# A change to a kernel

A Trainium2 kernel in raw Bass. Each change is traced through the code before it is run; then its result is given, and at the end why.

## The inputs

From the reference program:

~~~python
D_MODEL = 1024
BATCH = 1
SEQ = 128
DEPTH = 2
DEC_BATCH = 1
DEC_SEQ = 256
PAST_LEN = 128
GRID_W = 64
N_MIXERS = 2
N_RWKV_LAYERS = (DEPTH + 1) // 2
N_NA_LAYERS = DEPTH // 2
HEAD_DIM = 64
N_HEADS = D_MODEL // HEAD_DIM
DECAY_LORA = 64
ICLR_LORA = 64
GATE_LORA = 128
WIN_ROWS = 8
WIN_COLS = 16
N_GROUPS = 4
EXPERTS_PER_GROUP = 4
N_EXPERTS = N_GROUPS * EXPERTS_PER_GROUP
TOP_K_IN_GROUP = 2
D_EXPERT = 256
N_MOD = 6
NORM_EPS = 1e-6
GN_EPS = 64e-5
ATTN_BLOCK = 128
kernel_name = 'bidir_rwkv7_natten_hmoe_step'
~~~

## The kernel

This version passes the check below. Parts that the changes do not touch are left out, as marked.

~~~python
from contextlib import ExitStack
import numpy as np
import concourse.bass as bass
from concourse import mybir
F32 = mybir.dt.float32
BF16 = mybir.dt.bfloat16
I32 = mybir.dt.int32
ALU = mybir.AluOpType
ACT = mybir.ActivationFunctionType
AX = mybir.AxisListType
P = 128
D = 1024
DC = D // P
CTX, LAT = 128, 256
T = CTX + LAT
NT = T // P
H, HD = 16, 64
NS = 6
PIECE = 2048
NE, DE = 16, 256
# ... lines 21 to 31 left out
EPS, GN_EPS = 1e-6, 64e-5
GRID, ROWS = 64, LAT // 64
WIN_C = 16
BIG = 1e30
V_NMIX, V_NFFN, V_FIN, V_C, V_CCTX, V_MU, V_KK, V_KA, V_RK = 0, 16, 32, 40, 48, 56, 104, 112, 120
# ... lines 37 to 39 left out
S_Y, S_PF, S_PB, S_AF, S_AB, S_R, S_K, S_V, S_NKK = range(9)
# ... lines 41 to 43 left out
    same = (s[:, None] // HD) == (s[None, :] // HD)
# ... lines 45 to 86 left out
class Kernel:
    def __init__(self, nc, a, ctx):
# ... lines 89 to 93 left out
        sb = self.sb
        self.slab = sb("slab", [P, NSLAB, SLAB])
        self.ring = sb("ring", [P, NS, PIECE])
        self.ws = sb("ws", [P, 2 * 4864])
        self.ident = sb("ident", [P, P])
        self.mean = sb("mean", [P, P])
        self.vec = sb("vec", [P, NV])
# ... lines 101 to 106 stand in the diff
        self.ep0 = sb("ep0", [P, 2, DC, NT])
        self.epe = sb("epe", [P, 2, DC, NT])
        self.headsum = sb("headsum", [P, DC, H])
        self.causal = sb("causal", [P, 2, 2, P], BF16)
        self.level = sb("level", [P, 2, len(LEVELS), HD], BF16)
        self.lower = sb("lower", [P, 256])
        self.ones16 = self.slab[:, S_NKK, 0:88].bitcast(BF16)
        spare = self.slab[:, S_K:S_NKK + 1, DC * T:SLAB].bitcast(I32)
# ... lines 115 to 117 left out
        self.psum = ctx.enter_context(nc.psum_tensor("psum", [P, 8, 512], F32))
        self.side = [self.slab[:, i, D:D + PIECE] for i in (S_PB, S_AF, S_K, S_V, S_NKK, S_PF)]
        self.side_in = nc.alloc_semaphore(name="side_in")
        self.ring_in = [nc.alloc_semaphore(name=f"ring_in{i}") for i in range(NS)]
        self.phase_sems = []
        self.ada_in = [nc.alloc_semaphore(name=f"ada_in{i}") for i in range(4)]
    def sb(self, name, shape, dt=F32):
        return self.ctx.enter_context(self.nc.sbuf_tensor(name, shape, dt))
    def sem(self, name):
        self.phase_sems.append(self.nc.alloc_semaphore(name=name))
        return self.phase_sems[-1]
    def block(self):
        def run(body):
            with self.nc.Block() as block:
                body(block)
            self.nc.clear_and_free_semaphores(self.phase_sems)
            self.nc.all_engine_barrier()
            self.phase_sems = []
        return run
    def act3(self, s):
        return self.slab[:, s, 0:DC * T].rearrange("p (c t) -> p c t", c=DC)
# ... lines 139 to 146 left out
    def whole(src, parts=DC):
# ... lines 148 to 184 left out
def load_piece(k, eng, n, first=0):
    if n >= len(k.plan) or k.plan[n] is None:
        return
    slot, before = n % NS, n - NS
    while before >= first and k.plan[before] is None and before not in k.used:
        before -= NS
    if before >= first and before in k.used:
        sem, value = k.used[before]
        eng.wait_ge(sem, value)
    for dst, src in k.plan[n](slot):
        eng.dma_start(dst, src).then_inc(k.ring_in[slot], 16)
def load_side(k, eng, layer, pieces):
    for i in pieces:
        name, e = (("moe_w1", "moe_w3", "moe_w2")[i // 2], PAIR[SIDE][i % 2])
        eng.dma_start(k.side[i], k.a[name][layer][e].rearrange("(p c) n -> p (c n)", p=P)).then_inc(k.side_in, 16)
def take_piece(k, eng, n):
    eng.wait_ge(k.ring_in[n % NS], k.arrival[n])
    return k.ring[:, n % NS, :]
def prefetch(k, eng, first, last):
    for n in range(first + NS, last + NS):
        load_piece(k, eng, n, first)
def piece_cols(w):
    return w.rearrange("p (c n) -> p c n", c=DC)
def load_tokens(k, eng, dst, sem):
    eng.dma_start(dst[:, 0, :], k.a["x_prompt"][0]).then_inc(sem, 16)
    eng.dma_start(dst[:, 1:NT, :], k.a["x_sample"][0].rearrange("(n p) d -> p n d", p=P)).then_inc(sem, 16)
def phase_inputs(k):
# ... lines 212 to 214 left out
    sig_c, masks_in = k.sem("sig_c"), k.sem("masks_in")
# ... lines 216 to 222 left out
    def _(block):
        @block.sync
        def _(sp):
            sp.dma_start(k.ident[:], a["c_ident"]).then_inc(consts_in, 16)
            rvecs = [("norm_mix", 0, 16), ("norm_ffn", 16, 16), ("final_norm", 32, 8), ("c", 40, 8), ("c_ctx", 48, 8),
                     ("rwkv_mu", 56, 48), ("rwkv_k_k", 104, 8), ("rwkv_k_a", 112, 8), ("rwkv_r_k", 120, 8)]
            for n, at, m in rvecs:
                sp.dma_start(rows[0][at:at + m, :], flat(a[n])).then_inc(vec_in, 16)
            for n, at, m in (("rwkv_w0", 0, 16), ("rwkv_a0", 16, 16), ("rwkv_lnx_g", 32, 8), ("rwkv_lnx_b", 40, 8)):
                sp.dma_start(rows[1][at:at + m, :], flat(a[n])).then_inc(vec_in, 16)
            sp.dma_start(rows[2], flat(a["ada_b"])).then_inc(vec_in, 16)
            for n in range(pieces):
                load_piece(k, sp, n)
        @block.scalar
        def _(act):
            load_tokens(k, act, xt, x_in)
            act.dma_start(k.mean[:], a["c_mean"]).then_inc(masks_in, 16)
# ... lines 240 to 245 left out
            c2 = k.vec[:, V_C:V_C + 16].rearrange("p (s c) -> p c s", s=2)
            nc.scalar.activation(k.silu_c[:, :, 0:1], c2[:, :, 1:2], ACT.Silu).then_inc(sig_c, 1)
            nc.scalar.activation(k.silu_c[:, :, 1:2], c2[:, :, 0:1], ACT.Silu).then_inc(sig_c, 1)
            act.wait_ge(x_t, 4)
            nc.scalar.copy(x3[:, 4:8, :], k.psum[:, 4:8, 0:T]).then_inc(x_half, 1)
# ... lines 251 to 256 stand in the diff
        @block.tensor
        def _(pe):
            pe.wait_ge(consts_in, 16)
            pe.wait_ge(vec_in, 16 * 14)
            at = 0
            for r in rows:
                n = r.shape[0]
                last = nc.tensor.transpose(vp[:, at:at + n], r, k.ident[0:n, 0:n])
                at += n
# ... lines 266 to 274 left out
        def _(dve):
            dve.wait_ge(vec_t, 1)
            nc.vector.tensor_copy(k.vec[:], vp).then_inc(vec_ok, 1)
            dve.wait_ge(vec_ok, 1)
            nc.vector.tensor_scalar(k.omka[:], k.vec[:, V_KA:V_KA + 8], -1.0, 1.0, ALU.mult, ALU.add).then_inc(x_half, 1)
            dve.wait_ge(x_t, 8)
            nc.vector.tensor_copy(x3[:, 0:4, :], k.psum[:, 0:4, 0:T]).then_inc(x_half, 1)
def flat(ap):
    names = "abcdef"[:len(ap.shape)]
    s = " ".join(names)
# ... lines 285 to 290 stand in the diff
    k.taken += DC
# ... lines 292 to 297 stand in the diff
        def _(pe):
            for c in range(DC):
                w = take_piece(k, pe, first + c)
                for g in range(4):
                    last = nc.tensor.matmul(k.psum[32 * g:32 * g + 32, 0, :], k.silu_c[:, c, :], w[:, 512 * g:512 * g + 512],
# ... lines 303 to 384 stand in the diff
    k.taken += 14
    mixed = k.sem("mixed")
    proj, read_out = k.sem("proj"), k.sem("proj_read")
    step = k.sem("shift_step")
    h, dx = k.act3(S_PF), k.act3(S_PB)
    mix = [k.act3(S_AF), k.act3(S_AB)]
    r3, k3, v3 = k.act3(S_R), k.act3(S_K), k.tok3(S_V)
    t1, t2 = k.ws[:, 0:T], k.ws[:, T:2 * T]
    zeros, zero_ok, zero_out = k.slab[:, S_NKK, 0:512], k.sem("zero_ok"), k.sem("zero_out")
# ... lines 394 to 397 left out
    def _(block):
        @block.vector
        def _(dve):
            n = 0
            for t0, t1_ in ((0, CTX), (CTX, T)):
                nc.vector.tensor_tensor(dx[:, :, t0 + 1:t1_ - 1], h[:, :, t0:t1_ - 2], h[:, :, t0 + 2:t1_], ALU.add).then_inc(step, 1)
                nc.vector.tensor_copy(dx[:, :, t0:t0 + 1], h[:, :, t0 + 1:t0 + 2]).then_inc(step, 1)
# ... lines 405 to 417 left out
        def _(pe):
# ... lines 419 to 443 left out
            for j in range(4):
                w = piece_cols(take_piece(k, pe, first + 10 + j))
# ... lines 446 to 452 left out
                    last.then_inc(proj, 1)
                    o += 1
# ... lines 455 to 460 stand in the diff
            nc.gpsimd.memset(zeros, 0.0).then_inc(zero_ok, 1)
        @block.scalar
        def _(act):
# ... lines 464 to 469 left out
            nc.scalar.activation(t1, bank(0)[:, 0:T], ACT.Tanh).then_inc(read_out, 1)
# ... lines 471 to 475 left out
            for dst in (r3, k3):
                for c in range(DC):
                    act.wait_ge(proj, o + 1)
                    nc.scalar.copy(dst[:, c, :], bank(o)[:, 0:T]).then_inc(read_out, 1)
# ... lines 480 to 486 left out
def phase_rwkv_rates(k):
    nc = k.nc
    first = k.taken
# ... lines 490 to 495 left out
    t1, t2 = k.ws[:, 0:T], k.ws[:, T:2 * T]
    reset = k.ws[:, 768:768 + NT * (P + 1)]
    cast = k.ws[0:H, 1160:1160 + D].rearrange("h (c p) -> h c p", c=DC)
    norm2, norm, inverse = (k.ws[0:H, 2200 + T * i:2200 + T * i + T] for i in range(3))
    mid = [k.ws[:, 3356 + 24 * d:3356 + 24 * d + 24] for d in range(2)]
    state = k.ws[0:HD, 3410:3410 + 2 * D]
    k3, kk, sq = k.act3(S_K), k.act3(S_NKK), k.act3(S_AF)
# ... lines 503 to 506 left out
    def _(block):
# ... lines 508 to 542 left out
        def _(sp):
            sp.dma_start(reset, k.a["c_reset"]).then_inc(consts2, 16)
            sp.dma_start(k.ws[0:H, 1160:1160 + D], k.a["c_headcast"]).then_inc(consts2, 16)
            sp.dma_start(state.rearrange("i (e h j) -> i e h j", e=2, h=H),
                         k.a["state_rwkv"][0, 0].rearrange("e h i j -> i e h j")).then_inc(state_in, 16)
            for i in range(4):
                load_ada(k, sp, i)
            prefetch(k, sp, first, first + 1)
        @block.scalar
        def _(act):
# ... lines 553 to 564 left out
            for d in range(2):
                dst = k.act3((S_AF, S_AB)[d])
                for c in range(DC):
                    act.wait_ge(z_done, 16 + 8 * d + c + 1)
                    nc.scalar.activation(dst[:, c, :], z_bank(d, c), ACT.Sigmoid,
                                         bias=k.vec[:, V_A0 + 8 * d + c:V_A0 + 8 * d + c + 1]).then_inc(z_read, 1)
# ... lines 571 to 609 left out
ADA = [(0, j) for j in range(4, 12)] + [(1, j) for j in range(12)]
ADA_SLOTS = (5, 0, 1, 2)
def load_ada(k, eng, i):
    n, half = divmod(i, 2)
    layer, j = ADA[n]
    src = k.a["ada_w"][layer].rearrange("(c p) n -> p c n", p=P)[:, 4 * half:4 * half + 4, 512 * j:512 * j + 512]
    eng.dma_start(k.ring[:, ADA_SLOTS[i % 4], :].rearrange("p (c n) -> p c n", c=4), src).then_inc(k.ada_in[i % 4], 16)
def phase_scan(k):
# ... lines 618 to 634 left out
    def at(step, q, per, local):
# ... lines 636 to 639 left out
        step, q = (step, q + 1) if q < 3 else (step + 1, 0)
# ... lines 641 to 644 left out
    class Dir:
        def __init__(self, d):
# ... lines 647 to 691 left out
    def _(block):
# ... lines 693 to 878 left out
        def _(act):
            def exps(d, q, n, odd, which):
# ... lines 881 to 884 left out
                for i in which:
                    dst, sign = ((ar[:, :, 0, :], -1), (ar[:, :, 1, :], -1), (kb[:, 0, :, :], 1))[i]
# ... lines 887 to 905 left out
            def mod_copy(r):
                for n, o in blocks(r):
                    layer, j = ADA[n]
# ... lines 909 to 950 left out
        def _(dve):
# ... lines 952 to 977 left out
            def masked(r, d, i):
# ... lines 979 to 981 left out
                dst = (b.ab, b.ak)[i].rearrange("p e c g t -> p (e c) g t")
# ... lines 983 to 1053 left out
            bias = k.vec[:, V_ADAB + 16:V_ADAB + 96].unsqueeze(2).to_broadcast([P, 80, 2])
# ... lines 1055 to 1117 left out
        def _(sp):
# ... lines 1119 to 1151 left out
            for step, q in ROUNDS:
# ... lines 1153 to 1160 left out
                if step == 0:
                    for d, b in enumerate(D2):
                        sp.wait_ge(s_copied[d], q + 1)
                        dst = new[d][4 * q:4 * q + 4].rearrange("(c e) i j -> e i c j", e=2)
                        for e in range(2):
                            sp.dma_start(dst[e], b.s_ctx[64 * e:64 * e + 64]).then_inc(s_out[d], 16)
# ... lines 1167 to 1171 left out
def residual(k, dve, x, c, acc, gate_at, sem):
    for s, (t0, t1) in enumerate(((0, CTX), (CTX, T))):
        k.nc.vector.scalar_tensor_tensor(x[:, c, t0:t1], acc[:, t0:t1], k.mod[:, gate_at + c, s:s + 1], x[:, c, t0:t1],
                                         ALU.mult, ALU.add).then_inc(sem, 1)
def phase_rwkv_out(k):
    nc = k.nc
    first = k.taken
    k.taken += 13
    names = ("block_in", "cast_in", "x_in2", "rates_sum", "bonus_a", "bonus_b", "bonus_t", "mean_done", "less_mean", "y_squared",
             "var_done", "var_eps", "var_root", "rstd_ok", "bonus_done", "bonus_read", "vt_done", "bonus_ok", "rs_done", "y_scaled",
             "y_affine", "y_bonus", "g_done", "y_gated", "x_turned", "x_read", "o_done", "o_read", "omka2_ok")
    (block_in, cast_in, x_in, rates_sum, bonus_a, bonus_b, bonus_t, mean_done, less_mean, y_squared, var_done, var_eps, var_root,
     rstd_ok, bonus_done, bonus_read, vt_done, bonus_ok, rs_done, y_scaled, y_affine, y_bonus, g_done, y_gated, x_turned, x_read,
     o_done, o_read, omka2_ok) = (k.sem("post_" + n) for n in names)
    ones = k.ws[:, 0:P]
    cast = k.ws[0:H, 1160:1160 + D].rearrange("h (c p) -> h c p", c=DC)
# ... lines 1188 to 1193 stand in the diff
        @block.tensor
        def _(pe):
            pe.wait_ge(block_in, 16)
# ... lines 1197 to 1216 left out
            for c in range(DC):
                if c >= 2:
                    pe.wait_ge(x_read, c - 1)
# ... lines 1220 to 1227 left out
            for c in range(DC):
# ... lines 1229 to 1232 left out
                nc.tensor.matmul(k.psum[:, c % 2, 0:T], cast[:, c, :], rstd, start=True, stop=True).then_inc(rs_done, 1)
                if c >= 2:
                    pe.wait_ge(y_gated, c - 1)
                nc.tensor.matmul(k.psum[:, (7, 2)[c % 2], 0:T], g2[:, P * c:P * c + P], k.sgate[:], start=True, stop=True).then_inc(g_done, 1)
            k.used[first] = (g_done, 8)
            for o in range(DC):
                if o % 2 == 0:
                    w = piece_cols(take_piece(k, pe, first + 1 + o // 2))
                if o < 2:
                    pe.wait_ge(bonus_ok, 8)
                else:
                    pe.wait_ge(o_read, 2 * (o - 1))
                for c in range(DC):
                    pe.wait_ge(y_gated, c + 1)
                    last = nc.tensor.matmul(k.psum[:, 5 + o % 2, 0:T], w[:, c, P * (o % 2):P * (o % 2) + P], y[:, c, :],
# ... lines 1248 to 1264 stand in the diff
                act.wait_ge(less_mean, c + 1)
                nc.scalar.activation(sq[:, c, :], y[:, c, :], ACT.Square).then_inc(y_squared, 1)
                act.wait_ge(bonus_done, c + 1)
# ... lines 1268 to 1270 left out
            nc.scalar.activation(root, var, ACT.Sqrt).then_inc(var_root, 1)
            for c in range(DC):
                act.wait_ge(x_turned, c + 1)
                nc.scalar.copy(x[:, c, :], k.psum[:, 3 + c % 2, 0:T]).then_inc(x_read, 1)
            for c in range(DC):
# ... lines 1276 to 1281 stand in the diff
            dve.wait_ge(omka2_ok, 1)
            for c in range(DC):
                dve.wait_ge(mean_done, c + 1)
                nc.vector.scalar_tensor_tensor(y[:, c, :], k.psum[:, c % 2, 0:T], -1.0 / HD, y[:, c, :], ALU.mult, ALU.add).then_inc(less_mean, 1)
                dve.wait_ge(rates_sum, c // 2 + 1)
                nc.vector.tensor_scalar(tb[:, c, :], tb[:, c, :], k.vec[:, V_KA + c:V_KA + c + 1], omka2[:, c:c + 1],
# ... lines 1288 to 1291 left out
                nc.vector.scalar_tensor_tensor(tb[:, c, :], r3[:, c, :], k.vec[:, V_RK + c:V_RK + c + 1], tb[:, c, :],
# ... lines 1293 to 1300 left out
            nc.vector.reciprocal(rstd, root).then_inc(rstd_ok, 1)
            for c in range(DC + 1):
# ... lines 1303 to 1305 left out
                if c:
                    b = c - 1
                    dve.wait_ge(y_affine, b + 1)
                    nc.vector.tensor_tensor(y[:, b, :], y[:, b, :], af[:, b, :], ALU.add).then_inc(y_bonus, 1)
                    dve.wait_ge(g_done, b + 1)
# ... lines 1311 to 1319 stand in the diff
    for n, lo, hi in (("grp", 0, 4), ("exp", 4, 20)):
        eng.dma_start(w[:, :, lo:hi], a["moe_w_" + n][layer].rearrange("(c p) n -> p c n", p=P)).then_inc(sem, 16)
        eng.dma_start(bias[:, lo:hi], a["moe_b_" + n][layer].partition_broadcast(P)).then_inc(sem, 16)
    eng.dma_start(k.ws[:, 180:192], a["c_order"]).then_inc(sem, 16)
    eng.dma_start(k.ws[:, 1024:1024 + P + 2 * NT + THRESHOLDS + 2 * PAIRS], a["c_count"]).then_inc(sem, 16)
def phase_router(k, layer, h_slab):
# ... lines 1326 to 1328 left out
    logit_done, step, exps, rows_turned, rows_read, rows_out, chosen, ranked, placed, listed = (
        k.sem(f"router{layer}_{n}") for n in names)
    h, rows = k.act3(h_slab), k.tok3(S_R)
    w = k.ws[:, 0:DC * 20].rearrange("p (c n) -> p c n", c=DC)
    bias, order = k.ws[:, 160:180], k.ws[:, 180:192].rearrange("p (n j) -> p n j", n=NT)
# ... lines 1334 to 1337 left out
    at = [192]
# ... lines 1339 to 1349 left out
    at[0] = 1200
    pick = buf(2, NT, NE)
    rank, high, blk, pos, part = (buf(NT, NE) for _ in range(5))
    over, over_sum, over_at, flags = buf(NE), buf(NE), buf(NE), buf(OVER, NE)
# ... lines 1354 to 1362 left out
    def _(block):
        @block.sync
        def _(sp):
            load_side(k, sp, layer, range(5, 6))
            for n in range(NT):
                sp.wait_ge(rows_read, 2 * n + 2)
                sp.dma_start(a["h_rows"][P * n:P * n + P, :], rows[:, n, :]).then_inc(rows_out, 16)
            sp.wait_ge(rows_out, 16 * NT)
# ... lines 1371 to 1399 left out
        def _(act):
            for i in range(2 * NT):
                act.wait_ge(rows_turned, i + 1)
                nc.scalar.copy(rows[:, i // 2, :].rearrange("t (c p) -> t p c", c=DC)[:, 64 * (i % 2):64 * (i % 2) + 64, :],
                               k.psum[:, 3 + i % 4, :].rearrange("t (p c) -> t p c", c=DC)).then_inc(rows_read, 1)
            act.wait_ge(step, 3)
            nc.scalar.activation(gexp, rel, ACT.Exp).then_inc(exps, 1)
            act.wait_ge(step, SECOND)
            nc.scalar.activation(e2, m2, ACT.Exp).then_inc(exps, 1)
        @block.gpsimd
        def _(pool):
            nc.gpsimd.memset(ones, 1.0).then_inc(chosen, 1)
        @block.vector
        def _(dve):
# ... lines 1414 to 1446 left out
            total = k.psum[:, 7, 3 * NE:4 * NE]
# ... lines 1448 to 1494 left out
def phase_moe(k, layer):
    nc, a = k.nc, k.a
    first = k.taken
# ... lines 1498 to 1533 left out
    def _(block):
        @block.tensor
        def _(pe):
# ... lines 1537 to 1559 left out
            def flip(s):
# ... lines 1561 to 1564 left out
                for f in range(2):
                    at = 256 * (s % 2) + P * f
# ... lines 1567 to 1591 left out
        def _(sp):
            prefetch(k, sp, first, first + len(ringed))
# ... lines 1594 to 1653 left out
        def _(dve):
            for s in range(PAIRS):
# ... lines 1656 to 1665 left out
                nc.vector.tensor_copy(turned_hid[s % 2].rearrange("q (f s) -> q f s", f=2)[:, :, 0:n],
                                      k.psum[:, 4, 256 * (s % 2):256 * (s % 2) + 256].rearrange("q (f s) -> q f s", f=2)[:, :, 0:n]).then_inc(flip_ok, 1)
                dve.wait_ge(y_done, 2 * s + 2)
# ... lines 1669 to 1680 stand in the diff
        @block.sync
        def _(sp):
            for n in range(NT):
                for i in range(2):
                    sp.dma_start(got[i][:, n, :], a["y_rows"][T * i + P * n:T * i + P * n + P, :]).then_inc(fetched[n], 16)
        @block.tensor
        def _(pe):
            for n in range(NT):
                pe.wait_ge(summed, n + 1)
                for c in range(DC):
# ... lines 1691 to 1696 stand in the diff
                dve.wait_ge(fetched[n], 32)
                nc.vector.tensor_scalar(got[0][:, n, :], got[0][:, n, :], weight[:, 0, n:n + 1], None, ALU.mult).then_inc(weighed, 1)
                dve.wait_ge(weighed, n + 1)
                nc.vector.scalar_tensor_tensor(got[1][:, n, :], got[1][:, n, :], weight[:, 1, n:n + 1], got[0][:, n, :],
                                               ALU.mult, ALU.add).then_inc(summed, 1)
# ... lines 1702 to 1707 stand in the diff
    k.taken += 12
    proj, read_out, kt_done, kt_ok, stored = (k.sem("qkv_" + n) for n in ("done", "read", "kt_done", "kt_ok", "stored"))
    padded, rpb_in, pad_out, cap_in, bias_in, capped = (
# ... lines 1711 to 1713 left out
    h, q3, k3, v3 = k.act3(S_Y), k.act3(S_PF), k.act3(S_PB), k.tok3(S_V)
# ... lines 1715 to 1719 left out
    bias = slabs[:, 0:H * 6 * GRID].rearrange("p (h e n) -> p h e n", h=H, e=6)
# ... lines 1721 to 1725 left out
    def _(block):
# ... lines 1727 to 1753 left out
        def _(sp):
            sp.dma_start(k_tok, a["cache_na_k"][0, 0].rearrange("t h d -> t (h d)")).then_inc(ctx_in, 16)
            sp.dma_start(v_tok, a["cache_na_v"][0, 0].rearrange("t h d -> t (h d)")).then_inc(ctx_in, 16)
            prefetch(k, sp, first, first + 12)
            sp.wait_ge(kt_ok, 1)
            sp.dma_start(a["new_k"][0, 0].rearrange("t h d -> t (h d)"), new_k).then_inc(stored, 16)
            sp.wait_ge(read_out, 28)
            sp.dma_start(a["new_v"][0, 0].rearrange("t h d -> t (h d)"), v3[:, 0, :]).then_inc(stored, 16)
            sp.wait_ge(stored, 32)
        @block.scalar
        def _(act):
# ... lines 1765 to 1770 left out
            for half in range(2):
                for e in range(6):
                    row = e + 5 - half
                    src = bass.AP(tensor=a["scratch"].tensor, offset=row * P, ap=[[1, GRID], [15 * P, H], [1, GRID]])
                    act.dma_start(bias[64 * half:64 * half + 64, :, e, :], src).then_inc(bias_in, 16)
            for o in range(28):
                act.wait_ge(proj, o + 1)
                if o < 8:
                    nc.scalar.mul(q3[:, o, CTX:T].rearrange("p (r n) -> p r n", n=GRID),
                                  bank(o)[:, CTX:T].rearrange("p (r n) -> p r n", n=GRID)[:, :, ::-1], HD ** -0.5).then_inc(q_lat, 1)
                    nc.scalar.mul(q3[:, o, 0:CTX], bank(o)[:, 0:CTX], HD ** -0.5).then_inc(read_out, 1)
# ... lines 1782 to 1787 left out
        def _(dve):
            nc.vector.memset(k.ws[0:H, 1024:1024 + 15 * P], 0.0).then_inc(padded, 1)
            dve.wait_ge(kt_done, 1)
            nc.vector.tensor_copy(new_k.rearrange("p (b n) -> p b n", b=2), k.psum[:, 6:8, :]).then_inc(kt_ok, 1)
            dve.wait_ge(bias_in, 192)
            dve.wait_ge(cap_in, 16)
            for g in range(4):
                part = bias[:, 4 * g:4 * g + 4].rearrange("p h e n -> p (h e) n")
                nc.vector.tensor_tensor(part, part, cap.unsqueeze(1).to_broadcast([P, 24, GRID]), ALU.min).then_inc(capped, 1)
            dve.wait_ge(kc_done, 1)
            nc.vector.tensor_copy(kc.rearrange("p c t -> p (c t)").rearrange("p (b n) -> p b n", b=2), k.psum[:, 6:8, :]).then_inc(kc_ok, 1)
def phase_attention(k):
# ... lines 1800 to 1804 left out
    bias = slabs[:, 0:H * 6 * GRID].rearrange("p (h n) -> p h n", h=H)
    v_ctx = k.slab[:, S_NKK, D:2 * D]
    kc = k.slab[:, S_NKK, 2 * D:3 * D].rearrange("p (c t) -> p c t", c=DC)
    LK = LAT + CTX
    UNITS = [(0, 0), (1, 0), (0, 1), (1, 1)]
    CTX_TOP, SELF_TOP = (0, 2, 4, 5), (1, 3)
    EXPS = 2 * len(UNITS) + 2
    def probs(c, e, t):
        at = 1792 * (c % 3) + LK * (2 * e + t)
        return k.ws[:, at:at + LK]
    def probs_ctx(c, e):
        at = 1792 * (c % 3) + 4 * LK + CTX * e
        return k.ws[:, at:at + CTX]
    PT, LAG = 3 * 1792, 2
    def turned(c, e, j):
        at = PT + 1792 * (c % 2) + (1024 * e + 256 * j)
        return k.ws[:, at:at + 256]
    def turned_ctx(c, e):
        at = PT + 1792 * (c % 2) + 768 + 128 * e
# ... lines 1824 to 1830 left out
    def _(block):
# ... lines 1832 to 1892 left out
        def _(pool):
            for c in range(DC):
                pool.wait_ge(sum_ok, 2 * c + 2)
                inverse = stats(c, 26, 6)
                for e in range(2):
                    for t in range(2):
                        p = probs(c, e, t)
                        nc.gpsimd.tensor_scalar(p, p, inverse[:, 2 * t + e:2 * t + e + 1], None, ALU.mult).then_inc(p_ok, 1)
                    if e == 0:
                        for h in range(2):
                            p = probs_ctx(c, h)
                            nc.gpsimd.tensor_scalar(p, p, inverse[:, 4 + h:5 + h], None, ALU.mult).then_inc(p_ok, 1)
        @block.scalar
        def _(act):
            def exps(c, u):
# ... lines 1908 to 1916 left out
                if t == 0:
                    nc.scalar.activation(probs_ctx(c, e), score_bank(e, 0)[:, LK:LK + CTX], ACT.Exp,
                                         bias=stats(c, SELF_TOP[e], 1), accum_out=stats(c, 24 + e, 1)).then_inc(e_ok, 1)
            def turn_out(c, e):
# ... lines 1921 to 1923 left out
                if e == 0:
                    at = PT + 1792 * (c % 2) + 512
                    nc.scalar.copy(k.ws[:, at:at + 512], k.psum[:, 5, :]).then_inc(pt_act, 1)
# ... lines 1927 to 1935 left out
        def _(dve):
            def ctx_maxima(c, t):
                dve.wait_ge(s_done, 2 * c + t + 1)
                if t == 0:
                    src, dst = k.psum[:, 0:2, LAT:LAT + 2 * CTX].rearrange("p e (g n) -> p e g n", g=2), stats(c, 0, 4)
                    dst = dst.rearrange("p (e g) -> p e g", e=2)
                else:
                    src, dst = k.psum[:, 2:4, LAT:LK], stats(c, 4, 2)
                nc.vector.tensor_reduce(dst, src, AX.X, ALU.max, negate=True).then_inc(ctx_max, 1)
# ... lines 1945 to 1952 left out
            def turn_out(c, e):
# ... lines 1954 to 1956 left out
                at = PT + 1792 * (c % 2) + 1024 * e
                nc.vector.tensor_copy(k.ws[:, at:at + 512], k.psum[:, 4, :]).then_inc(pt_dve, 1)
            def sums(c):
# ... lines 1960 to 1962 left out
                nc.vector.reciprocal(stats(c, 26, 6), stats(c, 20, 6)).then_inc(sum_ok, 1)
            def put(c):
# ... lines 1965 to 1968 left out
                nc.vector.tensor_copy(ot[:, c, 0:CTX], o[:, LAT:LK]).then_inc(o_ok, 1)
            for c in range(DC + LAG):
# ... lines 1971 to 1977 left out
                if c < DC:
                    sums(c)
                if c >= LAG:
                    put(c - LAG)
def phase_na_out(k):
    nc = k.nc
    first = k.taken
# ... lines 1985 to 1990 stand in the diff
        def _(pe):
            for m in range(DC):
                if m % 2 == 0:
                    w = piece_cols(take_piece(k, pe, first + m // 2))
                if m >= 4:
                    pe.wait_ge(added, 2 * (m - 3))
                for c in range(DC):
                    last = nc.tensor.matmul(k.psum[:, 4 + m % 4, 0:T], w[:, c, P * (m % 2):P * (m % 2) + P], ot[:, c, :],
# ... lines 1999 to 2012 stand in the diff
    y, out = k.act3(y_slab), k.tok3(out_slab)
    @k.block()
    def _(block):
        @block.tensor
        def _(pe):
            for n in range(NT):
                for g in range(2):
                    for c in range(4):
                        last = nc.tensor.transpose(k.psum[:, 2 * n + g, P * c:P * c + P], y[:, 4 * g + c, P * n:P * n + P], k.ident[:])
                    last.then_inc(turned, 1)
        @block.vector
        def _(dve):
            for n in range(NT):
                for g in range(2):
                    dve.wait_ge(turned, 2 * n + g + 1)
                    nc.vector.tensor_copy(out[:, n, 512 * g:512 * g + 512], k.psum[:, 2 * n + g, :]).then_inc(read_out, 1)
        @block.sync
        def _(sp):
            for n in range(NT):
                sp.wait_ge(read_out, 2 * n + 2)
                dst = k.a["y_prompt"][0] if n == 0 else k.a["y_sample"][0, P * (n - 1):P * n, :]
                sp.dma_start(dst, out[:, n, :]).then_inc(stored, 16)
            sp.wait_ge(stored, 48)
# ... lines 2036 to 2040 left out
OUTPUTS = [("y_prompt", (1, CTX, D)), ("y_sample", (1, LAT, D)), ("new_state", (1, 1, 2, H, HD, HD)),
           ("new_k", (1, 1, CTX, H, HD)), ("new_v", (1, 1, CTX, H, HD))]
def program(nc, a, ctx):
    k = Kernel(nc, a, ctx)
    add_pieces(k)
# ... lines 2046 to 2069 stand in the diff
        s()
    return k
def kernel(**inputs):
# ... lines 2073 to 2091 left out
~~~

## The check

Each version is built for the chip and then run in the instruction-level simulator with its race detector on. The run must end, and the outputs must be finite and agree with the reference within bounds. A version can fail by a data race, a semaphore race, a deadlock, NaN or inf, wrong values, a read of memory that it has not written, or a refusal by the build. The simulator fills memory that was never written with NaN and refuses most reads of bytes that still belong to an earlier tile. The race detector takes semaphore waits and drains, with what follows from them, as order. Queue order serves between TensorE's matmuls and transposes, except in the row-tile case below; on another engine it does not order a compute instruction's write after an earlier compute instruction's read, whatever the distance. It also counts as data races, when nothing orders them, two engines on one PSUM bank and 32-partition quadrant, reads included; two matmuls from different row tiles of one tiling mode into one bank and quadrant; and two Pool instructions in which different Q7 cores both read or both write the same 16 partitions, the cores being counted from each operand's start partition. A wait on an engine's compute instruction covers its earlier compute instructions. Most reads of SBUF or PSUM bytes last written under another tensor's name are refused, padding included.

## Change 1, to the kernel above

~~~diff
--- before.py
+++ after.py
@@ -101,6 +101,7 @@
         self.mod = sb("mod", [P, 96, 2])
         self.silu_c = sb("silu_c", [P, DC, 32])
         self.sel = sb("sel", [P, 2])
+        self.eps = sb("eps", [P, 1])
         self.omka = sb("omka", [P, DC])
         self.sgate = sb("sgate", [P, T])
         self.s0t = sb("s0t", [P, 2, DC, HD])
@@ -251,6 +252,7 @@
         @block.gpsimd
         def _(pool):
             nc.gpsimd.memset(k.silu_c[:, :, 2:32], 0.0).then_inc(sig_c, 1)
+            nc.gpsimd.memset(k.eps[:], EPS).then_inc(sig_c, 1)
             pool.wait_ge(masks_in, 96)
             nc.gpsimd.tensor_copy(k.causal[:].rearrange("p d k t -> p (d k t)"), masks[:, 0:4 * P]).then_inc(sig_c, 1)
             nc.gpsimd.tensor_copy(k.level[:].rearrange("p d l t -> p (d l t)"), masks[:, 4 * P:]).then_inc(sig_c, 1)
@@ -285,6 +287,85 @@
     if len(ap.shape) > 1:
         ap = ap.rearrange(f"{s} -> ({s})")
     return ap.rearrange("(r q) -> r q", q=P)
+class Norm:
+    ACT_PART, POOL_PART, DVE_PART = (0, 1, 3, 4, 6), (2, 5), (7,)
+    SQ = 5000
+    def __init__(self, k, name, x_slab, h_slab, tmp_slab, v_gain, mod_at, banks):
+        self.k, self.mod_at = k, mod_at
+        names = ("squared", "added", "summed", "rooted", "inverted", "spread", "scaled", "gained", "moved")
+        (self.squared, self.added, self.summed, self.rooted, self.inverted, self.spread, self.scaled, self.gained, self.moved) = (
+            k.sem(f"{name}_{n}") for n in names)
+        self.x, self.h, self.tmp = k.act3(x_slab), k.act3(h_slab), k.act3(tmp_slab)
+        self.gain = k.vec[:, v_gain:v_gain + DC]
+        self.ms, self.rstd = k.psum[:, banks[0], 0:NT], k.psum[:, banks[1], 0:T]
+        at = self.SQ
+        self.total, self.sq = k.ws[:, at:at + T], [k.ws[:, at + T * (i + 1):at + T * (i + 2)] for i in range(2)]
+        at += 3 * T
+        self.root, self.inverse = k.ws[:, at:at + NT], k.ws[:, at + 4:at + 4 + NT]
+        self.warm = k.ws[:, at + 8:at + 9]
+        self.gs = k.ws[:, at + 16:at + 32].rearrange("p (c s) -> p c s", s=2)
+    def square(self, act, c):
+        dst = self.total if c == 0 else self.sq[c % 2]
+        if c >= 3:
+            act.wait_ge(self.added, c - 2)
+        self.k.nc.scalar.activation(dst, self.x[:, c, :], ACT.Square).then_inc(self.squared, 1)
+    def add(self, dve, c):
+        dve.wait_ge(self.squared, c + 1)
+        if c > 1:
+            dve.wait_ge(self.added, c - 1)
+        self.k.nc.vector.tensor_tensor(self.total, self.total, self.sq[c % 2], ALU.add).then_inc(self.added, 1)
+    def mean_of_total(self, pe):
+        pe.wait_ge(self.added, DC - 1)
+        for n in range(NT):
+            last = self.k.nc.tensor.matmul(self.ms[:, n:n + 1], self.total[:, P * n:P * n + P], self.k.mean[:, 0:1],
+                                           start=True, stop=True)
+        last.then_inc(self.summed, 1)
+    def mean_of(self, c, squares):
+        for n in range(NT):
+            last = self.k.nc.tensor.matmul(self.ms[:, n:n + 1], squares[:, P * n:P * n + P], self.k.mean[:, 0:1],
+                                           start=c == 0 and n == 0, stop=c == DC - 1 and n == NT - 1)
+        last.then_inc(self.summed, 1)
+    def warm_root(self):
+        self.k.nc.scalar.activation(self.warm, self.k.eps[:], ACT.Sqrt).then_inc(self.moved, 1)
+    def take_root(self, act, sums):
+        act.wait_ge(self.summed, sums)
+        self.k.nc.scalar.activation(self.root, self.ms, ACT.Sqrt, bias=self.k.eps[:]).then_inc(self.rooted, 1)
+    def invert(self, dve):
+        dve.wait_ge(self.rooted, 1)
+        self.k.nc.vector.reciprocal(self.inverse, self.root).then_inc(self.inverted, 1)
+    def broadcast(self, pe):
+        pe.wait_ge(self.inverted, 1)
+        for n in range(NT):
+            last = self.k.nc.tensor.matmul(self.rstd[:, P * n:P * n + P], self.inverse[:, n:n + 1].to_broadcast([P, P]), self.k.ident[:],
+                                           start=True, stop=True)
+        last.then_inc(self.spread, 1)
+    def scale(self, dve):
+        dve.wait_ge(self.spread, 1)
+        for c in range(DC):
+            self.k.nc.vector.tensor_tensor(self.tmp[:, c, :], self.x[:, c, :], self.rstd, ALU.mult).then_inc(self.scaled, 1)
+    def gains(self):
+        at = self.mod_at + DC
+        self.k.nc.vector.scalar_tensor_tensor(self.gs, self.k.mod[:, at:at + DC, :], 1.0,
+                                              self.gain.unsqueeze(2).to_broadcast([P, DC, 2]), ALU.add, ALU.mult).then_inc(self.gained, 1)
+    def shift_act(self, act):
+        act.wait_ge(self.gained, 1)
+        for c in self.ACT_PART:
+            act.wait_ge(self.scaled, c + 1)
+            for s, (t0, t1) in enumerate(((0, CTX), (CTX, T))):
+                self.k.nc.scalar.activation(self.h[:, c, t0:t1], self.tmp[:, c, t0:t1], ACT.Identity,
+                                            bias=self.k.mod[:, self.mod_at + c, s:s + 1], scale=self.gs[:, c, s:s + 1]).then_inc(self.moved, 1)
+    def shift_on(self, eng, ops, part):
+        eng.wait_ge(self.gained, 1)
+        for c in part:
+            eng.wait_ge(self.scaled, c + 1)
+            for s, (t0, t1) in enumerate(((0, CTX), (CTX, T))):
+                ops.tensor_scalar(self.h[:, c, t0:t1], self.tmp[:, c, t0:t1], self.gs[:, c, s:s + 1],
+                                  self.k.mod[:, self.mod_at + c, s:s + 1], ALU.mult, ALU.add).then_inc(self.moved, 1)
+    def scale_final(self, dve):
+        dve.wait_ge(self.spread, 1)
+        for c in range(DC):
+            self.k.nc.vector.scalar_tensor_tensor(self.h[:, c, :], self.x[:, c, :], self.gain[:, c:c + 1], self.rstd,
+                                                  ALU.mult, ALU.mult).then_inc(self.scaled, 1)
 def phase_ada(k):
     nc = k.nc
     first = k.taken
@@ -292,6 +373,8 @@
     multiplied, copied, turned, added = (k.sem(f"ada_{n}") for n in ("multiplied", "copied", "turned", "added"))
     rows = k.ws[:, 0:512]
     acc = k.psum[:, 1, :].rearrange("p (t g x) -> p g t x", t=4, g=4)[:, :, :, 0:2]
+    norm = Norm(k, "mix0", S_Y, S_PF, S_NKK, V_NMIX, 0, (2, 3))
+    squares = k.act3(S_AF)
     @k.block()
     def _(block):
         @block.tensor
@@ -303,82 +386,42 @@
                                             start=c == 0, stop=c == DC - 1)
                 last.then_inc(multiplied, 1)
                 k.used[first + c] = (multiplied, c + 1)
+                if c == 2:
+                    for o in range(DC):
+                        pe.wait_ge(norm.squared, o // 2 + 1)
+                        norm.mean_of(o, squares[:, o, :])
+                if c == 4:
+                    norm.broadcast(pe)
             pe.wait_ge(copied, 1)
             for t in range(4):
                 last = nc.tensor.transpose(k.psum[:, 1, P * t:P * t + P], rows[:, P * t:P * t + P], k.ident[:])
             last.then_inc(turned, 1)
         @block.sync
         def _(sp):
-            prefetch(k, sp, first, first + DC)
+            prefetch(k, sp, first, first + DC - 2)
         @block.scalar
         def _(act):
+            norm.warm_root()
+            for g in range(4):
+                nc.scalar.activation(squares[:, 2 * g:2 * g + 2, :], norm.x[:, 2 * g:2 * g + 2, :], ACT.Square).then_inc(norm.squared, 1)
+            norm.take_root(act, DC)
             act.wait_ge(multiplied, DC)
             nc.scalar.copy(rows, k.psum[:, 0, :]).then_inc(copied, 1)
+            norm.shift_act(act)
+        @block.gpsimd
+        def _(pool):
+            norm.shift_on(pool, nc.gpsimd, Norm.POOL_PART)
         @block.vector
         def _(dve):
+            norm.invert(dve)
+            norm.scale(dve)
             dve.wait_ge(turned, 1)
             bias = k.vec[:, V_ADAB:V_ADAB + 16].rearrange("p (g t) -> p g t", g=4)
             nc.vector.tensor_tensor(k.mod[:, 0:16, :].rearrange("p (g t) s -> p g t s", g=4), acc,
                                     bias.unsqueeze(3).to_broadcast([P, 4, 4, 2]), ALU.add).then_inc(added, 1)
-def phase_norm(k, name, x_slab, h_slab, tmp_slab, v_gain, mod_at, router=None):
-    nc = k.nc
-    squared, summed, meaned, rooted, scaled = (k.sem(f"{name}_{s}") for s in ("squared", "summed", "meaned", "rooted", "scaled"))
-    step, out_act = k.sem(f"{name}_step"), k.sem(f"{name}_act")
-    x, h, tmp = k.act3(x_slab), k.act3(h_slab), k.act3(tmp_slab)
-    acc = k.psum[:, 0, 0:T]
-    ms, root, rstd = (k.ws[:, 4096 + T * i:4096 + T * i + T] for i in range(3))
-    gs = k.ws[:, 4096 + 3 * T:4096 + 3 * T + 16].rearrange("p (c s) -> p c s", s=2)
-    router_in = k.sem(f"{name}_router_in")
-    gain = k.vec[:, v_gain:v_gain + DC]
-    @k.block()
-    def _(block):
-        @block.sync
-        def _(sp):
-            if router is not None:
-                load_router(k, router, sp, router_in)
-                load_side(k, sp, router, range(5))
-                sp.wait_ge(router_in, 96)
-        @block.scalar
-        def _(act):
-            for g in range(4):
-                nc.scalar.activation(tmp[:, 2 * g:2 * g + 2, :], x[:, 2 * g:2 * g + 2, :], ACT.Square).then_inc(squared, 1)
-            act.wait_ge(meaned, 1)
-            nc.scalar.activation(root, ms, ACT.Sqrt).then_inc(rooted, 1)
-            if mod_at is not None:
-                for c in range(4, DC):
-                    act.wait_ge(scaled, c - 3)
-                    for s, (t0, t1) in enumerate(((0, CTX), (CTX, T))):
-                        nc.scalar.activation(h[:, c, t0:t1], tmp[:, c, t0:t1], ACT.Identity,
-                                             bias=k.mod[:, mod_at + c, s:s + 1], scale=gs[:, c, s:s + 1]).then_inc(out_act, 1)
-        @block.tensor
-        def _(pe):
-            for c in range(DC):
-                pe.wait_ge(squared, c // 2 + 1)
-                last = nc.tensor.matmul(acc, k.mean[:], tmp[:, c, :], start=c == 0, stop=c == DC - 1)
-            last.then_inc(summed, 1)
-        @block.vector
-        def _(dve):
-            if mod_at is not None:
-                nc.vector.scalar_tensor_tensor(gs, k.mod[:, mod_at + DC:mod_at + 2 * DC, :], 1.0,
-                                               gain.unsqueeze(2).to_broadcast([P, DC, 2]), ALU.add, ALU.mult).then_inc(step, 1)
-            else:
-                nc.vector.tensor_copy(gs[:, :, 0], gain).then_inc(step, 1)
-            dve.wait_ge(summed, 1)
-            nc.vector.tensor_scalar(ms, acc, EPS, None, ALU.add).then_inc(meaned, 1)
-            dve.wait_ge(rooted, 1)
-            nc.vector.reciprocal(rstd, root).then_inc(step, 1)
-            dve.wait_ge(step, 2)
-            for c in list(range(4, DC)) + list(range(4)):
-                nc.vector.tensor_tensor(tmp[:, c, :], x[:, c, :], rstd, ALU.mult).then_inc(scaled, 1)
-            for c in range(4):
-                dve.wait_ge(scaled, c + 5)
-                if mod_at is None:
-                    nc.vector.tensor_scalar(h[:, c, :], tmp[:, c, :], gs[:, c, 0:1], None, ALU.mult).then_inc(step, 1)
-                    nc.vector.tensor_scalar(h[:, c + 4, :], tmp[:, c + 4, :], gs[:, c + 4, 0:1], None, ALU.mult).then_inc(step, 1)
-                else:
-                    for s, (t0, t1) in enumerate(((0, CTX), (CTX, T))):
-                        nc.vector.tensor_scalar(h[:, c, t0:t1], tmp[:, c, t0:t1], gs[:, c, s:s + 1],
-                                                k.mod[:, mod_at + c, s:s + 1], ALU.mult, ALU.add).then_inc(step, 1)
+            dve.wait_ge(added, 1)
+            norm.gains()
+            norm.shift_on(dve, nc.vector, Norm.DVE_PART)
 def phase_rwkv_project(k):
     nc = k.nc
     first = k.taken
@@ -455,6 +498,8 @@
                 k.used[first + 10 + j] = (proj, o)
         @block.sync
         def _(sp):
+            for n in range(first + NS - 2, first + NS):
+                load_piece(k, sp, n, n)
             prefetch(k, sp, first, first + 14)
         @block.gpsimd
         def _(pool):
@@ -1188,6 +1233,7 @@
     var, root, rstd = (k.ws[0:H, 2200 + T * i:2200 + T * i + T] for i in range(3))
     omka2 = k.ws[:, 130:138]
     y, sq, tb = k.act3(S_Y), k.act3(S_PF), k.act3(S_PB)
+    norm, router_in = Norm(k, "ffn0", S_AB, S_Y, S_PF, V_NFFN, 24, (3, 4)), k.sem("ffn0_router_in")
     af, ab, r3, k3, v3, xt, x = (k.act3(S_AF), k.act3(S_AB), k.act3(S_R), k.act3(S_K), k.tok3(S_V), k.tok3(S_NKK), k.act3(S_AB))
     @k.block()
     def _(block):
@@ -1248,17 +1294,28 @@
                                             start=c == 0, stop=c == DC - 1)
                 last.then_inc(o_done, 1)
                 k.used[first + 1 + o // 2] = (o_done, o + 1)
+            pe.wait_ge(x_read, 8)
+            norm.mean_of_total(pe)
+            norm.broadcast(pe)
         @block.sync
         def _(sp):
             sp.dma_start(ones, k.a["c_block"]).then_inc(block_in, 16)
             sp.dma_start(k.ws[0:H, 1160:1160 + D], k.a["c_headcast"]).then_inc(cast_in, 16)
             load_tokens(k, sp, xt, x_in)
             prefetch(k, sp, first - NS + 4, first)
-            prefetch(k, sp, first, first + 13)
+            load_piece(k, sp, first + 17, first + 17)
+            load_piece(k, sp, first + 18, first)
+            sp.wait_ge(y_gated, 8)
+            load_router(k, 0, sp, router_in)
+            load_side(k, sp, 0, range(5))
+            for n in range(first + 13, first + 17):
+                load_piece(k, sp, n, first)
+            sp.wait_ge(router_in, 96)
         @block.gpsimd
         def _(pool):
             for g in range(4):
                 nc.gpsimd.tensor_tensor(tb[:, 2 * g:2 * g + 2, :], af[:, 2 * g:2 * g + 2, :], ab[:, 2 * g:2 * g + 2, :], ALU.add).then_inc(rates_sum, 1)
+            norm.shift_on(pool, nc.gpsimd, Norm.POOL_PART)
         @block.scalar
         def _(act):
             for c in range(DC):
@@ -1276,6 +1333,12 @@
                 act.wait_ge(y_scaled, c + 1)
                 nc.scalar.activation(y[:, c, :], y[:, c, :], ACT.Identity, bias=k.vec[:, V_LB + c:V_LB + c + 1],
                                      scale=k.vec[:, V_LG + c:V_LG + c + 1]).then_inc(y_affine, 1)
+            norm.warm_root()
+            for o in range(DC):
+                act.wait_ge(o_read, 2 * o + 2)
+                norm.square(act, o)
+            norm.take_root(act, 1)
+            norm.shift_act(act)
         @block.vector
         def _(dve):
             nc.vector.tensor_scalar(omka2, k.omka[:], 2.0, None, ALU.mult).then_inc(omka2_ok, 1)
@@ -1311,9 +1374,16 @@
                     dve.wait_ge(y_bonus, b + 1)
                     nc.vector.tensor_tensor(y[:, b, :], y[:, b, :], k.psum[:, (7, 2)[b % 2], 0:T], ALU.mult).then_inc(y_gated, 1)
             dve.wait_ge(x_read, 8)
+            norm.gains()
             for o in range(DC):
                 dve.wait_ge(o_done, o + 1)
                 residual(k, dve, x, o, k.psum[:, 5 + o % 2, 0:T], 16, o_read)
+                if o >= 2:
+                    norm.add(dve, o - 1)
+            norm.add(dve, DC - 1)
+            norm.invert(dve)
+            norm.scale(dve)
+            norm.shift_on(dve, nc.vector, Norm.DVE_PART)
 def load_router(k, layer, eng, sem):
     a = k.a
     w, bias = k.ws[:, 0:DC * 20].rearrange("p (c n) -> p c n", c=DC), k.ws[:, 160:180]
@@ -1669,12 +1739,13 @@
                 if s >= 2:
                     dve.wait_ge(y_out[s % 2], 16 * (s // 2))
                 nc.vector.tensor_copy(ys[s % 2][0:n, 512:D], k.psum[0:n, 6, :]).then_inc(y_half1, 1)
-def phase_moe_out(k, layer, x_slab):
+def phase_moe_out(k, layer, x_slab, name, v_gain, mod_at):
     nc, a = k.nc, k.a
     fetched = [k.sem(f"moe{layer}_fetched{n}") for n in range(NT)]
     weighed, summed, y_turned, x_added = (k.sem(f"moe{layer}_{n}") for n in ("weighed", "summed", "y_turned", "x_added"))
     got = [k.tok3(S_R), k.tok3(S_PF)]
     x = k.act3(x_slab)
+    norm = Norm(k, name, x_slab, S_Y, S_PF, v_gain, mod_at, (0, 1))
     weight = k.ws[:, WEIGHT_AT:WEIGHT_AT + 2 * NT].rearrange("p (k n) -> p k n", k=2)
     @k.block()
     def _(block):
@@ -1691,6 +1762,26 @@
                     last = nc.tensor.transpose(k.psum[:, c, P * n:P * n + P], got[1][:, n, P * c:P * c + P], k.ident[:])
                     if n == NT - 1:
                         last.then_inc(y_turned, 1)
+            pe.wait_ge(x_added, 4)
+            for c in range(DC):
+                pe.wait_ge(norm.squared, c + 1)
+                norm.mean_of(c, norm.total if c == 0 else norm.sq[c % 2])
+            norm.broadcast(pe)
+        @block.scalar
+        def _(act):
+            norm.warm_root()
+            for c in range(DC):
+                act.wait_ge(x_added, 2 * c + 2)
+                if c >= 3:
+                    act.wait_ge(norm.summed, c - 1)
+                nc.scalar.activation(norm.total if c == 0 else norm.sq[c % 2], x[:, c, :], ACT.Square).then_inc(norm.squared, 1)
+            norm.take_root(act, DC)
+            if mod_at is not None:
+                norm.shift_act(act)
+        @block.gpsimd
+        def _(pool):
+            if mod_at is not None:
+                norm.shift_on(pool, nc.gpsimd, Norm.POOL_PART)
         @block.vector
         def _(dve):
             for n in range(NT):
@@ -1702,6 +1793,14 @@
             for c in range(DC):
                 dve.wait_ge(y_turned, c + 1)
                 residual(k, dve, x, c, k.psum[:, c, 0:T], 48 * layer + 40, x_added)
+            if mod_at is not None:
+                norm.gains()
+                norm.invert(dve)
+                norm.scale(dve)
+                norm.shift_on(dve, nc.vector, Norm.DVE_PART)
+            else:
+                norm.invert(dve)
+                norm.scale_final(dve)
 def phase_qkv(k):
     nc, a = k.nc, k.a
     first = k.taken
@@ -1985,6 +2084,7 @@
     k.taken += 6
     done, added = (k.sem("na_out_" + n) for n in ("done", "added"))
     ot, x = k.act3(S_Y), k.act3(S_AB)
+    norm, router_in = Norm(k, "ffn1", S_AB, S_Y, S_PF, V_NFFN + 8, 72, (0, 1)), k.sem("ffn1_router_in")
     @k.block()
     def _(block):
         @block.tensor
@@ -1999,14 +2099,40 @@
                                             start=c == 0, stop=c == DC - 1)
                 last.then_inc(done, 1)
                 k.used[first + m // 2] = (done, m + 1)
+            norm.mean_of_total(pe)
+            norm.broadcast(pe)
         @block.sync
         def _(sp):
-            prefetch(k, sp, first, first + 6)
+            load_router(k, 1, sp, router_in)
+            load_side(k, sp, 1, range(5))
+            for n in (first + 10, first + 11):
+                load_piece(k, sp, n, n)
+            for n in range(first + 6, first + 10):
+                load_piece(k, sp, n, first)
+            sp.wait_ge(router_in, 96)
+        @block.scalar
+        def _(act):
+            norm.warm_root()
+            for m in range(DC):
+                act.wait_ge(added, 2 * m + 2)
+                norm.square(act, m)
+            norm.take_root(act, 1)
+            norm.shift_act(act)
+        @block.gpsimd
+        def _(pool):
+            norm.shift_on(pool, nc.gpsimd, Norm.POOL_PART)
         @block.vector
         def _(dve):
+            norm.gains()
             for m in range(DC):
                 dve.wait_ge(done, m + 1)
                 residual(k, dve, x, m, k.psum[:, 4 + m % 4, 0:T], 64, added)
+                if m >= 2:
+                    norm.add(dve, m - 1)
+            norm.add(dve, DC - 1)
+            norm.invert(dve)
+            norm.scale(dve)
+            norm.shift_on(dve, nc.vector, Norm.DVE_PART)
 def phase_store(k, y_slab, out_slab):
     nc = k.nc
     turned, read_out, stored = (k.sem("store_" + n) for n in ("turned", "read", "stored"))
@@ -2046,24 +2172,19 @@
     steps = [
         lambda: phase_inputs(k),
         lambda: phase_ada(k),
-        lambda: phase_norm(k, "mix0", S_Y, S_PF, S_NKK, V_NMIX, 0),
         lambda: phase_rwkv_project(k),
         lambda: phase_rwkv_rates(k),
         lambda: phase_scan(k),
         lambda: phase_rwkv_out(k),
-        lambda: phase_norm(k, "ffn0", S_AB, S_Y, S_PF, V_NFFN, 24, router=0),
         lambda: phase_router(k, 0, S_Y),
         lambda: phase_moe(k, 0),
-        lambda: phase_moe_out(k, 0, S_AB),
-        lambda: phase_norm(k, "mix1", S_AB, S_Y, S_PF, V_NMIX + 8, 48),
+        lambda: phase_moe_out(k, 0, S_AB, "mix1", V_NMIX + 8, 48),
         lambda: phase_qkv(k),
         lambda: phase_attention(k),
         lambda: phase_na_out(k),
-        lambda: phase_norm(k, "ffn1", S_AB, S_Y, S_PF, V_NFFN + 8, 72, router=1),
         lambda: phase_router(k, 1, S_Y),
         lambda: phase_moe(k, 1),
-        lambda: phase_moe_out(k, 1, S_AB),
-        lambda: phase_norm(k, "final", S_AB, S_Y, S_PF, V_FIN, None),
+        lambda: phase_moe_out(k, 1, S_AB, "final", V_FIN, None),
         lambda: phase_store(k, S_Y, S_PF),
     ]
     for s in steps:
~~~

### Trace

1. The diff, in order.
 - `eps` [P,1] is added, with a Pool memset on it in phase_inputs that increments `sig_c`.
 - Class `Norm` has nine semaphores, `ws` 5000 to 6184, and two PSUM banks.
 - phase_ada gets norm mix0 (banks 2,3; squares in S_AF; tmp in S_NKK), and its prefetch is two pieces shorter. phase_norm goes.
 - phase_rwkv_project loads those two pieces.
 - phase_rwkv_out gets ffn0 (banks 3,4), router and side loads, and a new piece order.
 - phase_moe_out gets mix1/final (banks 0,1).
 - phase_na_out gets ffn1 (banks 0,1) and the same kind of loads.
 - The step list shrinks.

2. `eps`. Its writer is `memset(k.eps[:], EPS)`. Its first reader is `warm_root` in phase_ada, after the block end and `all_engine_barrier`. The printed `sig_c` increments have no printed wait. Growth is 4 bytes plus any padding. NSLAB, SLAB, NV and LEVELS are left out, so the SBUF total cannot be formed. The kernel is plainly large, so a little space risk remains.

3. Norm arithmetic. `ms[:, n]` takes `total[:, 128n:128n+128]` as stationary and `mean[:, 0:1]` as moving, giving the token's column of the mean. Root is Sqrt(ms+eps) with a [P,1] bias. `broadcast` uses inverse repeated over 128 stationary columns against ident: out[m,t] = inverse[t]. Shapes: three outputs of [128,128] at columns 0, 128, 256 of one bank. The operands are SBUF fp32 and the output is PSUM. Each start=True clears bits and leaves earlier columns' data, as the Trainium skill's PSUM page states, and nothing accumulates afterwards.

4. Does `mean_of` lose columns 1 and 2, with start set only at c=0, n=0? That first matmul clears the bits of the bank on all four quadrants. n=1 and n=2 find clear bits and overwrite. At c=1 all three add; at c=7 they add and the last, n=2, stops. The sums are right.

5. phase_ada order. PE at c=2 runs o=0..7 with `squared >= o//2+1`, i.e. 1,1,2,2,3,3,4,4, against four ACT increments. `summed` reaches 8, ACT takes the root, DVE inverts, and PE at c=4 waits `inverted >= 1`. ACT reaches `multiplied >= 8` only after the root, and DVE reaches `turned` only after scale, so no cycle forms. Banks: PE in 0, ACT reading 2, DVE reading 3, then `acc` in 1. DVE waits `added >= 1` before `gains`, and ACT and Pool wait `gained`, which also covers the `mod` write. Parts (0,1,3,4,6), (2,5), (7) cover 0 to 7 once each.

6. Pieces around ada. `prefetch(first, first+6)` issues first+6 to first+11. The missing first+12 and first+13 are project's first+4 and first+5, and `range(first + NS - 2, first + NS)` is just those. With first=n no wait is made, but the old slot users are ada's pieces 6 and 7, consumed before the barrier. Each slot keeps its load order, so the arrival counts hold.

7. rwkv_out pieces. The old loop issued first+6 to first+18; the new code issues 17, 18, 13 to 16. Are 6 to 12 lost? PE takes only first (g2) and first+1 to first+4, and `taken` grows by 13. The plan is left out; 5 to 12 have no taker in the printed lines, and `load_piece` steps over None entries, which suits them. Piece 18 then walks 12, 6, 0 and waits `g_done >= 8`; 13 walks 7, 1 and waits `o_done >= 2`; 16 reaches 4 and waits 8. Piece 17 uses the slot of 5, which has no taker. These loads stay ordered.

8. Router load over `ws` 0:192 and 1024 upward, while `ones` (0:128), `omka2` (130:138) and `cast` (1160 on, 16 partitions) live there. SP waits `y_gated >= 8`. That DVE instruction follows `g_done >= 8`, whose PE matmul comes after all the rs matmuls reading cast and the block sums reading ones. omka2 is read by DVE earlier. Six DMAs give 96, matching `wait_ge(router_in, 96)`.

9. Side loads into S_PB, S_AF, S_K, S_V, S_NKK, columns 1024 to 3071. The last readers of tb, k3, af and xt precede y_gated 8 by DVE order or through PE. The bonus and vt lines are partly left out, but their results feed y_bonus. S_AB, S_Y and S_PF, which the norm uses, are not among the five.

10. Square/add ping-pong in rwkv_out. c=0 writes total, 1 sq[1], 2 sq[0]; 3 rewrites sq[1] after `added >= 1`, which is add(1). At c=7 it waits 5, i.e. add(5), the last reader of sq[1]. DVE runs add(1) after residual 2 and needs squared 2, which needs o_read 4, already given. Adds 1 to 7 give 7 = DC-1. Consecutive in-place adds wait on `added`. No deadlock.

11. Reuse of S_Y and S_PF there. tmp is written after `spread`, which follows every PE read of y and sq. h is written after `scaled`, hence after the o matmuls. DVE's own earlier accesses are covered through inverted and spread, not queue order alone. PE waits `x_read >= 8` before touching bank 3, where ACT read x; bank 4 likewise.

12. moe_out. PE waits `x_added >= 4`: residuals c=0 and 1 have read banks 0 and 1 before ms and rstd overwrite them. ACT c=3 waits `summed >= 2`, so mean_of(1) is done with sq[1]; c=7 waits 6, so mean_of(5) is. tmp shares S_PF with got[1], whose transposes are earlier on PE than spread. WEIGHT_AT is left out; only the `warm` write at 6160 could meet it early. In final form gain and rstd multiply x into S_Y, and phase_store reads it after the barrier.

13. na_out. The projection uses banks 4 to 7, the norm 0 and 1. `added` (na_out) reaches 16 and `norm.added` 7, under different names. Pieces first+10 and 11 need slots of 4 and 5, which have no taker here; 6 to 9 wait for `done` 2, 4, 6, 8. All of 6 to 11 are covered. ot in S_Y is overwritten only after spread.

14. Weighing. No fault is found in the printed lines. The riskiest new access is the side and router load inside rwkv_out, closed by `sp.wait_ge(y_gated, 8)`. Left-out constants leave some doubt over space and over `ws` neighbours. The forecast is a pass.

Verdict before the run: it passes the check (chance of passing: 82 in 100).

### Result

The version passed the check. It also gave the right result on a Trainium2 chip.

## Why change 1 passed

A near version failed with a data race:

~~~text
RaceCondition: Single-core race (core 0)
WRITE(ring) without proper synchronization with prior op WRITE(ring) that updates ring_in5 to 64, but this WRITE only waited on ring_in5 >= 48. Both are SDMA packets (numbered per (queue, engine) ring, over the whole run, in the order their producers registered them): prior is packets on HWDGE queue of SP (qSPDynamicHW) engines 0,1,2,3,4,5,6,7,8,9,10,11,12,13,14,15 (#269 on engine 0); current is packets on HWDGE queue of SP (qSPDynamicHW) engines 0,1,2,3,4,5,6,7,8,9,10,11,12,13,14,15 (#279 on engine 0): same ring (engine 0), but no packet from #269 up to (not including) #279 carries DMB or WB, [cut]
[cut]
~~~

From that version to this one:

~~~diff
--- before.py
+++ after.py
@@ -1304,6 +1304,6 @@
             load_tokens(k, sp, xt, x_in)
             prefetch(k, sp, first - NS + 4, first)
-            for n in (first + 17, first + 18):
-                load_piece(k, sp, n, n)
+            load_piece(k, sp, first + 17, first + 17)
+            load_piece(k, sp, first + 18, first)
             sp.wait_ge(y_gated, 8)
             load_router(k, 0, sp, router_in)
~~~

The tightest place is the refill of the ring slot that held `first`. In `phase_rwkv_out`, `load_piece(k, sp, first + 18, first)` steps back by `NS` = 6 through first+12 and first+6 to `first`, and finds `k.used[first] = (g_done, 8)`. SP therefore waits `g_done >= 8`. Those matmuls read the piece only after the tensor engine's arrival wait (the `g2` take itself is left out), so both the old write and its reads are finished.

The near version passed `n` as the last argument. Then `before >= first` is false at once and no wait is issued. Its message reports two writes of `ring`: the earlier one brings `ring_in5` to 64, while the later one had waited only for 48. The pair is likely the loads of `first` and first+18, since only that call's wait differs. One SP queue did not help: the message finds no barrier between the packets, and the Trainium skill's DMA page says a later transfer may finish before an earlier one and that the completion semaphore must be waited on.

First+17 still passes itself. By the counts, the last loaded piece in its slot is likely first-7, taken in the rates phase before the barrier; the plan is left out.

The trace in hindsight. Step 7 decided it: it walked piece 18 back through 12, 6 and 0 to `g_done >= 8`, the wait the near version lacks. Recounted, piece 13 waits `o_done >= 2`, piece 16 waits 8, and the removed prefetch did cover first+6 to first+18. Step 14 named the side and router load as riskiest; the near run shows the slot refill is at least as exposed. Steps 7 and 13 rested on the left-out plan for pieces without a taker, step 2 on left-out sizes, steps 8 and 9 on left-out readers, and step 12 on `WEIGHT_AT`. The pass settles the space doubt for the build, and the chip gave the right result.

To carry over. When a ring prefetch loop is split into single loads with a lower bound on the look-back, follow each load back to the slot's last real piece and check that its wait, or an earlier wait or barrier, covers that piece's arrival and reads, since sharing one DMA queue does not order the two writes.
